# A change to a kernel

A Trainium2 kernel in raw Bass. Each change is traced through the code before it is run; then its result is given, and at the end why.

## The inputs

From the reference program:

~~~python
D_MODEL = 1024
BATCH = 1
SEQ = 256
DEPTH = 4
N_MIXERS = 3
HEAD_DIM = 64
N_HEADS = 12
MIX_WIDTH = N_HEADS * HEAD_DIM
N_MEM = 256
N_MEM_HEADS = 4
MEM_WIDTH = N_MEM_HEADS * HEAD_DIM
ROPE_DIM = HEAD_DIM // 4
ROPE_THETA = 500000.0
POS_OFFSET_RANGE = 8192
IDX_HEADS = 8
IDX_DIM = 64
TOPK_MAX = 256
QBLOCK_A = 64
DIL_PAIRS = ((128, 1), (512, 4), (2048, 16))
B_GROUP_HEADS = 4
B_V_DIM = MIX_WIDTH // B_GROUP_HEADS
MOBA_BLOCK = 256
MOBA_TOPK = 3
QBLOCK_C = 16
D_FF = -(-8 * D_MODEL // (3 * 256)) * 256
ALPHA = (2 * DEPTH) ** 0.25
BETA = (8 * DEPTH) ** -0.25
LN_EPS = 1e-5
WIDTH_A = 3 * MIX_WIDTH + IDX_HEADS * IDX_DIM + IDX_HEADS + IDX_DIM + MEM_WIDTH
WIDTH_BC = 3 * MIX_WIDTH + MEM_WIDTH
DEPTH_2 = 2
RW_HEADS = 8
RW_HEAD = 64
RW_DIM = RW_HEADS * RW_HEAD
RW_LORA_W = 64
RW_LORA_A = 64
RW_LORA_G = 128
RW_SPLITS = [RW_DIM, 2 * RW_DIM, 3 * RW_DIM, 3 * RW_DIM + RW_LORA_W,
             3 * RW_DIM + RW_LORA_W + RW_LORA_A]
SG_GROUPS = 4
SG_CHUNK = 128
def setup_inputs(seed=0):
    out = dict(first_inputs(seed))
    for name, value in second_inputs(seed + 1).items():
        if name != "x":
            out[name + "_2"] = value
    return out
def setup_inputs(seed=0):
    import zlib
    import numpy as np
    out = dict(_drawn_inputs(seed))
    spreads = {}
    factors = {'mem_ln_g': 8.0,
     'mem_ln_b': 5.239,
     'idx_kn_g': 6.04,
     'idx_kn_b': 8.0,
     'rw_w2_2': 8.0,
     'rw_a0_2': 2.786,
     'rw_k_k_2': 6.945,
     'rw_k_a_2': 4.851,
     'rw_gn_g_2': 8.0,
     'rw_gn_b_2': 8.0,
     'sg_ln_g_2': 8.0,
     'sg_ln_b_2': 8.0,
     'mla_q_norm_2': 8.0,
     'mla_kv_norm_2': 8.0,
     'moe_b_group_2': 8.0,
     'moe_b_expert_2': 8.0}
    for name, (base, spread) in spreads.items():
        noise = np.random.default_rng([zlib.crc32(name.encode()), seed]).standard_normal(out[name].shape)
        drawn = base * np.exp(spread * noise) if base else spread * noise
        out[name] = jnp.asarray(drawn.astype(out[name].dtype))
    for name, factor in factors.items():
        out[name] = (out[name] * factor).astype(out[name].dtype)
    return out
~~~

## The kernel

This version passes the check below. Parts that the changes do not touch are left out, as marked.

~~~python
import math
from contextlib import ExitStack, contextmanager
import numpy as np
import concourse.bass as bass
from concourse import mybir
ALU = mybir.AluOpType
ACT = mybir.ActivationFunctionType
AX = mybir.AxisListType
F32 = mybir.dt.float32
I32 = mybir.dt.int32
U32 = mybir.dt.uint32
P = 128
D = 1024
SEQ = 256
NT = SEQ // P
KD = D // P
# ... lines 17 to 44 left out
XA_HEADS = 4
XA_SCALE = (D // XA_HEADS) ** -0.5
# ... lines 47 to 54 left out
RING = 12
# ... lines 56 to 60 left out
def expert_slots(first, layer):
# ... lines 62 to 75 left out
    behind = [oldest[(count + n) % RING] for n in range(RING)]
    elsewhere = [s for s in cycle if s not in oldest][:rest - whole]
    last = behind[:rest - whole - len(elsewhere)] + elsewhere
# ... lines 79 to 95 left out
BC_CHUNKS = ((0, 512), (512, 512), (1024, 512), (2304, 256), (1536, 512), (2048, 256))
FIRST_CHUNKS = (((2304, 512), (2816, 328), (0, 512), (512, 512), (1024, 512), (1536, 512), (2048, 256)), BC_CHUNKS, BC_CHUNKS)
# ... lines 98 to 122 left out
        at, n = CONST_AT[name]
# ... lines 124 to 154 left out
class Tally:
    def __init__(self, sem, ahead=0):
# ... lines 157 to 159 left out
    def skip(self, k=1):
        self.n += k
    def next(self, k=1):
        self.n += k
        return self.value()
# ... lines 165 to 175 left out
    first = {t: t.n for t in per}
# ... lines 177 to 186 left out
def build(nc, A, out):
    ctx = ExitStack()
    with ctx:
# ... lines 190 to 202 left out
        arena = ctx.enter_context(nc.sbuf_tensor("arena", [P, ARENA], F32))
        spare = ctx.enter_context(nc.sbuf_tensor("spare", [P, 2, SLOT], F32))
        def at(offset, *dims):
            n = math.prod(dims)
            assert offset + n <= ARENA, (offset, dims)
            v = arena[:, offset:offset + n]
            if len(dims) == 1:
                return v
            names = "abcde"[:len(dims)]
            return v.rearrange(f"p ({' '.join(names)}) -> p {' '.join(names)}",
                               **dict(zip(names, dims)))
        xT = at(0, KD, SEQ)
        mixT = at(2048, KD, SEQ)
        memT = at(4096, KD, SEQ)
        PROJ = 6144
# ... lines 218 to 220 left out
        QKT = PROJ + NT * WIDTH_A
# ... lines 222 to 224 left out
        ATT = QKT + 21 * SEQ + NT * 512
# ... lines 226 to 239 left out
        x_sums = at(2048, 4, 4, P)
# ... lines 241 to 336 left out
        mla_p = at(ATT, NT, MLA_IN)
        mla_qpe = at(ATT + 1088, NT, MLA_HEADS, 2, 32)
        mla_tmp = at(ATT + 3200, 4, 256)
        mla_kpe = at(ATT + 4224, NT, 4, 32)
        rope2 = at(ATT + 4480, 64)
        mla_qr = at(ATT + 4608, NT, MLA_HEADS * 32)
        latentT = at(2304, 4, SEQ)
        xa_v = at(PROJ, NT, D)
        xa_qT = at(PROJ + 2048, KD, SEQ)
        second_memT = spare[:, 0, :].rearrange("p (k q) -> p k q", k=KD)
# ... lines 347 to 353 stand in the diff
        root_in, root_out, root_power = roots[:, 0:2, :], roots[:, 2:4, :], roots[:, 4, :]
# ... lines 355 to 375 left out
        proj_done = sem("proj_done")
# ... lines 377 to 381 left out
        smax_done, exp_done, p_done = sem("smax_done"), sem("exp_done"), sem("p_done")
# ... lines 383 to 396 left out
        chunk_first, chunk_copied = sem("chunk_first"), sem("chunk_copied")
        chunk_summed, chunk_middle = sem("chunk_summed"), sem("chunk_middle")
# ... lines 399 to 473 left out
        ffn_columns = []
# ... lines 475 to 480 stand in the diff
        def chunk_quarters(places):
# ... lines 482 to 485 left out
        def _(sp):
            free = Tally(slots_used, ahead=RING)
# ... lines 488 to 499 left out
            def load_chunk(w, c, n, per=4):
                K = w.shape[0]
# ... lines 502 to 713 left out
        def _(pe):
# ... lines 715 to 726 left out
            t_chunk = Tally(chunk_summed)
# ... lines 728 to 734 left out
            tr_items = [0]
# ... lines 736 to 768 left out
            def output_products(kind, stored, behind_first, xT_free, loads=(1, 1, 1, 1), free_slots=0, bank_read=None):
                rows = []
                sums, heads = row_sums(kind), head_sums(kind)
                slots = []
                projection_slots.append((slots, stored, xT_free))
                def part(u, n):
                    (w11, third), (w21, w22) = quarters(rows[u])
                    h11, h12, h21, h22 = head_quarters(kind, u)
                    first, second, fourth = sums[u]
# ... lines 778 to 821 left out
            def linear_by_tile(srcT, K, widths, between, told_apart=False):
                kt = K // P
                even_lin()
                head = []
                for i, n in enumerate(widths):
                    pair = 2 * (lin_items[0] % 2)
                    lin_items[0] += 1
                    if t_proj.due():
                        pe.wait_ge(proj_done, t_proj.value())
                    if i == 1:
                        pe.wait_ge(y_taken, t_taken.n)
                    w = [ring[:, slot(), 0:4 * n].rearrange("p (k n) -> p k n", k=4) for _ in range(kt // 4)]
                    for k in range(kt):
                        mm(lin[:, pair, 0:n], srcT[:, k, 0:P], w[k // 4][:, k % 4, :], start=k == 0, stop=k == kt - 1)
                    head.append((pair, n, w))
                between()
                await_transposes(1)
                for i, (pair, n, w) in enumerate(head):
                    for k in range(kt):
                        if i == 0 and k == 4:
                            await_transposes()
                        last = mm(lin[:, pair + 1, 0:n], srcT[:, k, P:2 * P], w[k // 4][:, k % 4, :], start=k == 0, stop=k == kt - 1)
                        if not told_apart:
                            if k % 4 == 3:
                                last.then_inc(slots_used, 1)
                        elif k == kt - 1:
# ... lines 848 to 854 stand in the diff
                lin_items[0] += 1
                if t_proj.due():
                    pe.wait_ge(proj_done, t_proj.value())
                for k0 in range(0, kt, per):
# ... lines 859 to 864 stand in the diff
                            last = mm(lin[:, pair + t, 0:n], srcT[:, k0 + k, t * P:(t + 1) * P], w[:, k, :],
                                      start=k0 + k == 0, stop=k0 + k == kt - 1)
                        if t == NT - 1:
                            last.then_inc(slots_used, 1)
                        if after_each is not None:
                            after_each()
            def linear(srcT, K, N, fresh=False):
                for c, n in chunks_of(N):
                    linear_chunk(srcT, K, n, None, fresh and c == 0)
# ... lines 874 to 910 left out
            def x_columns(t, free_slots=0):
                pe.wait_ge(ln_done, t_ln.next())
                for b in range(0, KD, 4):
                    transposes([x[:, t, (b + j) * P:(b + j + 1) * P] for j in range(4)], free_slots if b == 0 else 0)
            def await_transposes(but=0):
                pe.wait_ge(tr_done, tr_items[0] - but)
# ... lines 917 to 943 left out
            def attend_pairs(pairs, between=None, behind_logits=None, banks_free=None, behind_turns=None):
                base, count = pairs_done[0], len(pairs)
                pairs_done[0] += count
                def logits(i):
                    j = base + i
                    parts, _, causal_pair = pairs[i]
# ... lines 950 to 972 left out
                def values(i):
                    j = base + i
                    _, v, causal_pair = pairs[i]
# ... lines 976 to 994 left out
                pe.wait_ge(proj_done, t_proj.n + (1 if between is not None else 2))
# ... lines 996 to 1048 left out
            def ffn(second_tile=None):
# ... lines 1050 to 1055 left out
                def factors(u, n, j):
                    (w11, third), (w21, w22) = quarters(weights[u][j])
                    first, second, fourth = [weight_sums[:, u % 2, j, i, :, :] for i in range(3)]
# ... lines 1059 to 1110 left out
                def part(u, n):
                    (w11, third), (w21, w22) = quarters(rows[u])
                    h12, h21, h22, h11 = [hidden[:, u, i, :] for i in range(4)]
                    first, second, fourth = [hidden_sums[:, u, i, :] for i in range(3)]
# ... lines 1115 to 1144 left out
            def first_keys(between):
# ... lines 1146 to 1149 left out
                w = [ring[:, slot(), :].rearrange("p (k n) -> p k n", k=4) for _ in range(2)]
                for blk in range(4):
# ... lines 1152 to 1155 left out
                    for k in range(KD):
                        if blk == 0 and k % 4 == 0:
                            await_transposes(1 - k // 4)
# ... lines 1159 to 1172 stand in the diff
                a, b, c, d = banks_of_chunk(pair)
                bank = {1: a[:, 0, :], 2: a[:, 1, :], 6: b[:, 0, :], 4: b[:, 1, :], 5: c[:, 0, :], 7: c[:, 1, :], 3: d[:, 0, :]}
                def product(n):
                    w, moving = factors[n]
                    if by_columns:
                        for j in range(2):
                            for k in range(4):
                                last = mm(bank[n][:, j * P:(j + 1) * P], w[:, k, j * P:(j + 1) * P], moving[:, k, :], start=k == 0, stop=k == 3)
                    else:
# ... lines 1182 to 1194 stand in the diff
                product(4)
                for i, n in enumerate((7, 5, 6)):
                    if fresh:
                        pe.wait_ge(tokens_summed, summed + i + 1)
# ... lines 1199 to 1205 stand in the diff
            def mixer_ab():
                def held_chunk(n, per, t, w):
# ... lines 1208 to 1210 left out
                    if not w:
                        w += [ring[:, slot(), 0:per * n].rearrange("p (k n) -> p k n", k=per) for _ in range(KD // per)]
                    for k in range(KD):
                        last = mm(lin[:, t, 0:n], xT[:, k, t * P:(t + 1) * P], w[k // per][:, k % per, :], start=k == 0, stop=k == KD - 1)
# ... lines 1215 to 1272 left out
                parts = [slice(64 * e, 64 * e + 64) for e in range(2)]
# ... lines 1274 to 1483 left out
            def memory_attention(layer):
                def second_columns():
                    x_columns(1, 2)
                    if layer:
                        await_transposes()
                    ffn_columns.append(tr_items[0])
                if layer == 0:
# ... lines 1491 to 1499 stand in the diff
                    x_columns(0)
                    even_lin()
                    pe.wait_ge(y_taken, t_taken.n - 1)
                    for _ in memory_values(*half_bank()):
# ... lines 1504 to 1506 left out
                def first_scores():
# ... lines 1508 to 1515 stand in the diff
                        cross_turn(h + n)
# ... lines 1517 to 1551 left out
            def moe(layer):
# ... lines 1553 to 1586 left out
                slots, _ = expert_slots(place[0], layer)
# ... lines 1588 to 1607 left out
                def expert_parts(k):
                    parts = []
# ... lines 1610 to 1656 left out
                for i in range(ROUNDS):
                    if i == 1 and values_ahead(layer):
                        early_memory()
                    for gate_or_up in range(2):
                        for half in range(2):
# ... lines 1662 to 1665 left out
                            parts = expert_parts(4)
# ... lines 1667 to 1696 left out
                    for half in range(2):
# ... lines 1698 to 1700 left out
                        parts = expert_parts(2)
# ... lines 1702 to 1760 left out
            for layer in range(FIRST_LAYERS):
                kind = kind_of(layer)
                proj = projA if kind == 0 else projBC
                width = WIDTH_A if kind == 0 else WIDTH_BC
                widths = [n for _, n in FIRST_CHUNKS[kind]]
                if layer == 0:
                    memory_left = memory_columns()
                    for c, n in enumerate(widths[:3]):
                        linear_chunk(xT, D, n, (lambda: next(memory_left)) if c == 2 else None, c == 0)
                    hold(2)
                    for _ in memory_left:
                        pass
# ... lines 1773 to 1780 stand in the diff
                    transposes([mkv[:, t, b * P:(b + 1) * P] for b in range(2) for t in range(NT)])
                def sequence_head(b0):
                    transposes([proj[:, t, (b0 + b) * P:(b0 + b + 1) * P] for b in range(2) for t in range(NT)])
                def sequence_heads():
                    pe.wait_ge(rope_done, t_rope.next())
                    for b0 in range(0, 12, 2):
                        sequence_head(b0)
                        yield
# ... lines 1789 to 1831 left out
                if kind == 0:
# ... lines 1833 to 1839 left out
                    linear_chunk(xT, D, widths[3], lambda: next(scores_left))
                    memory_left = memory_heads_inside()
                    linear_chunk(xT, D, widths[4], lambda: next(memory_left, None))
                    heads_left = sequence_heads()
                    first_heads = heads_behind_first()
                    linear_chunk(xT, D, widths[5], lambda: next(first_heads))
                    linear_chunk(xT, D, widths[6], lambda: next(heads_left, None))
# ... lines 1847 to 1866 stand in the diff
                if kind == 1:
                    hold(1)
# ... lines 1869 to 1871 left out
                    first, last_values = attend_pairs(mem_pairs, behind_logits=lambda: unit_values(0, lin[:, 2:4, :], proj),
# ... lines 1873 to 1917 left out
        def _(act):
# ... lines 1919 to 1925 left out
            tr_items = [0]
            lin_items = [0]
            proj_items = [0]
# ... lines 1929 to 1933 left out
            def evacuate_chunks(K, chunks, dst):
                for lo, n in chunks:
                    act.wait_ge(slots_used, used.next(max(1, K // 512)))
                    pair = 2 * (lin_items[0] % 2)
                    lin_items[0] += 1
                    proj_items[0] += 1
                    nc.scalar.activation(dst[:, :, lo:lo + n], lin[:, pair:pair + 2, 0:n],
                                         ACT.Copy).then_inc(proj_done, 1)
            def evacuate_transposes(dst, rows=P, scale=1.0):
# ... lines 1943 to 1947 left out
                nc.scalar.activation(dst, trp[0:rows, b, 0:n].rearrange("p (a b) -> p a b", a=shape[1]),
                                     ACT.Copy, scale=scale).then_inc(tr_done, 1)
# ... lines 1950 to 1955 left out
            def attend_pairs(kinds, between=None):
                base, count = pairs_done[0], len(kinds)
                pairs_done[0] += count
                def exps(i, e):
# ... lines 1960 to 1963 left out
                    for t in range(NT):
                        c = logit_columns(t, causal_pair)
                        p = pair_P[j % 3][:, e, c]
                        last = nc.scalar.activation(p, p if causal_pair else logit_bank(j, e)[:, c], ACT.Exp, bias=pair_max[:, j % 3, e, t:t + 1],
                                                    scale=-1.0 if causal_pair else 1.0)
                    last.then_inc(pair_exps, 1)
                def turned(i, e):
# ... lines 1971 to 1975 left out
                    nc.scalar.activation(pair_PT[j % 2][:, e, 0:n], trp[:, e, 0:n], ACT.Copy).then_inc(pair_PT_done, 1)
# ... lines 1977 to 1992 left out
            def unit_turns(u):
                if u:
                    act.wait_ge(unit_summed, u)
                for e in range(2):
                    act.wait_ge(unit_turned, 2 * u + e + 1)
                    nc.scalar.activation(unit_PT[:, e, 0:384], trp[:, e, 0:384], ACT.Copy).then_inc(unit_PT_done, 1)
# ... lines 1999 to 2004 left out
            def cross_turned(h):
                act.wait_ge(pt_full, t_pt.next())
                nc.scalar.activation(PT[:, h % 2, :, :].rearrange("p k q -> p (k q)"), trp[:, h % 2, :],
                                     ACT.Copy).then_inc(pt_done, 1)
            def cross_outputs(h):
                for b in range(2):
                    act.wait_ge(pv_full, t_pv.next())
                    nc.scalar.activation(mixT[:, 2 * h + b, :], cross_bank(h, b), ACT.Copy).then_inc(pv_done, 1)
            def ffn(second_tile=None):
                def first_copies():
                    for u in range(FFN_UNITS):
                        act.wait_ge(first_products, t_first.next())
                        a = product_banks(u)[0]
                        nc.scalar.activation(first_part[:, u % 2, :, :], a[:, 0, :, :], ACT.Copy).then_inc(first_copied, 1)
# ... lines 2019 to 2030 left out
            def first_product(dst):
                act.wait_ge(pe_for_act, t_pe.next())
                nc.scalar.activation(dst, out_banks[1], ACT.Copy).then_inc(act_for_vec, 1)
            def mixer_ab():
# ... lines 2035 to 2042 left out
                def held_chunk(which, t):
# ... lines 2044 to 2047 left out
                    nc.scalar.activation(p_ab[:, t, lo:lo + n], lin[:, t, 0:n], ACT.Copy).then_inc(proj_done, 1)
                def shift(which):
                    lo, n = AB_MIXED[which]
                    dst = shifted[which]
                    act.wait_ge(proj_done, proj_items[0])
# ... lines 2053 to 2077 left out
                def shift_values(t):
                    lo, n = AB_VALUES
                    act.wait_ge(proj_done, proj_items[0])
# ... lines 2081 to 2100 left out
                for level in range(1, 6):
                    for t in range(NT):
                        act.wait_ge(t1_full, NT * (level - 1) + t + 1)
                        nc.scalar.activation(rw_T1[:, t, :, :].rearrange("p h k -> p (h k)"), lin[:, t, :], ACT.Copy).then_inc(t1_done, 1)
                for t in range(NT):
                    act.wait_ge(z_full, t + 1)
                    nc.scalar.activation(rw_Z[:, t, :], sco[:, t, :], ACT.Copy).then_inc(z_done, 1)
                def correction(t, e):
                    rs = slice(64 * e, 64 * e + 64)
                    act.wait_ge(sa_full, 2 * t + e + 1)
                    nc.scalar.activation(rw_SA[rs, :, :], lin[rs, 0:2, 256 * t:256 * t + 256], ACT.Copy, scale=-1.0).then_inc(sa_done, 1)
                correction(0, 0)
                act.wait_ge(wt_full, 1)
                for t in range(NT):
                    nc.scalar.activation(rw_WT[:, t, :].rearrange("p (a e s) -> p e a s", a=4, e=2),
                                         sco[:, :, 256 * t:256 * t + 256].rearrange("p e (a s) -> p e a s", a=4), ACT.Copy).then_inc(wt_done, 1)
                for t, e in ((0, 1), (1, 0), (1, 1)):
# ... lines 2118 to 2120 left out
                    nc.scalar.activation(rw_rS[rs, t, :].rearrange("p (a o d) -> p o a d", o=2, d=64),
                                         sco[rs, :, 256 * t:256 * t + 256].rearrange("p o (a d) -> p o a d", a=4), ACT.Copy).then_inc(rs_done, 1)
# ... lines 2123 to 2126 left out
            def evacuate_columns(dst, chunks, scale=1.0):
                for c in chunks:
                    act.wait_ge(slots_used, used.next(2))
                    pair = 2 * (lin_items[0] % 2)
                    lin_items[0] += 1
# ... lines 2132 to 2144 stand in the diff
                lin_items[0] += 1
                proj_items[0] += 1
                nc.scalar.activation(dst, lin[:, pair, :].rearrange("p (a b) -> p a b", a=2), ACT.Copy).then_inc(proj_done, 1)
            def mla():
                def evacuate_full(dst, scale=1.0):
# ... lines 2150 to 2152 left out
                    proj_items[0] += 1
# ... lines 2154 to 2156 left out
                    nc.scalar.activation(dst, src, ACT.Copy, scale=scale).then_inc(proj_done, 1)
# ... lines 2158 to 2168 left out
                for b in range(0, 8, 2):
                    evacuate_transposes(mlaT[:, 17 + b:19 + b, :], scale=96 ** -0.5)
# ... lines 2171 to 2173 left out
            def memory_attention(layer):
                even_lin()
# ... lines 2176 to 2186 stand in the diff
                    for n in range(2):
                        cross_turned(h + n)
# ... lines 2189 to 2193 left out
            def moe(layer):
                for t in range(NT):
                    tile_columns(xT, t)
# ... lines 2197 to 2206 left out
                def gathered():
                    for half in range(2):
                        act.wait_ge(tr_full, t_tr.next())
                        nc.scalar.activation(rowsT[:, 4 * half:4 * half + 4, :].rearrange("p a b -> p (a b)"), trp[:, banks[half], :],
                                             ACT.Copy).then_inc(tr_done, 1)
# ... lines 2212 to 2217 left out
                for i in range(ROUNDS):
                    if i == 1 and values_ahead(layer):
                        act.wait_ge(slots_used, used.next(2))
                        nc.scalar.activation(xa_kT[:, 0:4, :].rearrange("p (n a) b -> p n (a b)", n=2), lin[:, 2:4, :], ACT.Copy).then_inc(early_memory_done, 1)
                        act.wait_ge(slots_used, used.next(2))
                        nc.scalar.activation(xa_late_v, lin[:, 2:4, :], ACT.Copy).then_inc(early_memory_done, 1)
                    act.wait_ge(slots_used, used.next(2 * TOGETHER))
                    nc.scalar.activation(pair_silu, sco[:, 0, :], ACT.Silu).then_inc(silu_done, 1)
                    if i == 0 and values_ahead(layer):
                        nc.scalar.activation(xa_head_v[1], lin[:, 0, :].rearrange("p (t n) -> p t n", t=NT), ACT.Copy).then_inc(proj_done, 1)
                    used.skip(2 * TOGETHER)
                    act.wait_ge(tr_full, t_tr.next())
                    nc.scalar.activation(pair_hT.rearrange("p a b -> p (a b)"), trp[:, banks[0], :], ACT.Copy).then_inc(tr_done, 1)
                    act.wait_ge(tr_full, t_tr.next())
                    nc.scalar.activation(spreadT.rearrange("p a b -> p (a b)"), trp[:, banks[1], 0:NT * P], ACT.Copy).then_inc(tr_done, 1)
                    if i + 1 < ROUNDS:
                        gathered()
                    if i == ROUNDS - 1:
                        act.wait_ge(lin_full, t_lin.next())
                        nc.scalar.activation(pair_y[:, 0:512], lin[:, 0, :], ACT.Copy).then_inc(pair_out, 1)
                        act.wait_ge(slots_used, used.next(2 * TOGETHER))
                        nc.scalar.activation(pair_y[:, 512:D], lin[:, 1, :], ACT.Copy).then_inc(pair_out, 1)
                        break
                    act.wait_ge(slots_used, used.next(2 * TOGETHER))
                    nc.scalar.activation(pair_y, lin[:, 0:2, :].rearrange("p a b -> p (a b)"), ACT.Copy).then_inc(pair_out, 1)
# ... lines 2243 to 2247 left out
                with act.If(overflow):
                    for n in range(KD // 2):
                        act.wait_ge(rest_turned[layer], n + 1)
                        nc.scalar.activation(rest_xT[:, 2 * n:2 * n + 2, :].rearrange("p k q -> p (k q)"), trp[:, n % 2, :],
                                             ACT.Copy).then_inc(rest_columns[layer], 1)
# ... lines 2253 to 2256 left out
            columns(xT)
            for layer in range(FIRST_LAYERS):
                kind = kind_of(layer)
# ... lines 2260 to 2266 stand in the diff
                    used.skip(1)
                    tile_columns(memT, 1)
# ... lines 2269 to 2271 left out
                def memory_heads():
                    evacuate_transposes(qkT[:, 17:19, :], scale=DH ** -0.5)
                    evacuate_transposes(qkT[:, 19:21, :])
                def sequence_heads(blocks=range(0, 12, 2)):
                    for b in blocks:
                        evacuate_transposes(qkT[:, b:b + 2, :], scale=DH ** -0.5 if b < 6 else 1.0)
# ... lines 2278 to 2280 left out
                if kind == 0:
# ... lines 2282 to 2294 left out
                    evacuate_chunks(D, chunks[4:5], proj)
                    sequence_heads((0, 2, 4))
                    evacuate_chunks(D, chunks[5:6], proj)
                    sequence_heads((6, 8, 10))
# ... lines 2299 to 2304 stand in the diff
                    unit_exponents(0)
                    evacuate_chunks(D, chunks[4:5], proj)
                    unit_exponents(1)
                    last_chunk()
                    unit_turns(0)
                    attend_pairs(mem_pairs)
# ... lines 2311 to 2321 stand in the diff
                tile_columns(xT, 0)
                if layer + 1 < FIRST_LAYERS:
                    tile_columns(xT, 1)
# ... lines 2325 to 2327 left out
                else:
                    ffn(lambda: tile_columns(xT, 1))
                used.skip(1)
                columns(xT)
# ... lines 2332 to 2353 left out
        def _(pool):
# ... lines 2355 to 2380 left out
            def make_rows(matrix, sums):
                (w11, w12), (w21, w22) = [[q[:, 0, :] for q in both] for both in quarters(matrix)]
                first, second, fourth = sums
# ... lines 2384 to 2386 left out
                nc.gpsimd.tensor_tensor(fourth, w21, second, ALU.subtract).then_inc(rows_made, 1)
            def make_heads(quarter, sums):
                h11, h12, h21, h22 = quarter
                first, second, fourth = [sums[:, i, :] for i in range(3)]
# ... lines 2391 to 2393 left out
                nc.gpsimd.tensor_tensor(fourth, h12, second, ALU.subtract).then_inc(heads_made, 1)
# ... lines 2395 to 2423 left out
        def _(dve):
# ... lines 2425 to 2435 left out
            summed_chunks, chunk_slots = [0], []
# ... lines 2437 to 2446 left out
            def passed(n, loads=1):
                for _ in range(n):
                    ring_fill[place[0] % RING] += 16 * loads
                    place[0] += 1
                used.skip(n)
# ... lines 2452 to 2456 left out
            def ask_root(v, op, c, scale=None):
# ... lines 2458 to 2461 left out
                else:
                    V.tensor_scalar(root_in[:, b, 0:n], v, scale, c, ALU.mult, op).then_inc(root_asked, 1)
# ... lines 2464 to 2541 left out
            def add_groups(u):
                dve.wait_ge(unit_exps, u + 1)
                first, second, third = [[unit_P[u][:, :, unit_columns(t, g)] for t in range(NT)] for g in range(3)]
# ... lines 2545 to 2595 left out
            def cross_attention():
# ... lines 2597 to 2608 left out
                for h in range(0, XA_HEADS, 2):
                    for n in range(2):
                        maxima(h + n)
# ... lines 2612 to 2618 stand in the diff
                    for i, h in enumerate((0, 2, 1, 3, 4, 6, 5, 7)):
                        if i % 2 == 0:
                            dve.wait_ge(dots_done, t_dots.next())
                        prev = causal[:, t, :] if i == 0 else idx_score[:, t, :]
                        ins = V.scalar_tensor_tensor(idx_score[:, t, :], idx_relu[:, n % 2, i % 2, :], proj[:, t, 2816 + h:2817 + h], prev,
# ... lines 2624 to 2646 left out
            def sum_weights(matrices, firsts, seconds, fourths):
                parts = [quarters(w) for w in matrices]
# ... lines 2649 to 2671 left out
            def sum_hidden(units):
                h12, h21, h22, h11 = [hidden[:, units, i, :] for i in range(4)]
                first, second, fourth = [hidden_sums[:, units, i, :] for i in range(3)]
                V.tensor_tensor(first, h21, h22, ALU.add).then_inc(dve_step, 1)
                dve.wait_ge(dve_step, t_step.next())
                V.tensor_tensor(second, first, h11, ALU.subtract).then_inc(dve_step, 1)
# ... lines 2678 to 2684 stand in the diff
                    dve.wait_ge(slot_full[n], ring_fill[n] + 16)
# ... lines 2686 to 2692 stand in the diff
                V.tensor_tensor(w12, w22, w12, ALU.subtract)
# ... lines 2694 to 2700 stand in the diff
                    if len(dst.shape) == 3 and len(product.shape) == 2:
                        product, other = [v.rearrange("p (j s) -> p j s", j=2) for v in (product, other)]
                    if scale is None:
                        return V.tensor_tensor(dst, other, product, ALU.add)
                    return V.scalar_tensor_tensor(dst, product, scale, other, ALU.mult, ALU.add)
                dve.wait_ge(chunk_copied, t_chunk_copied.next())
                dve.wait_ge(slots_used, before + 1)
                add(parts[0][0], a[:, 1, :], chunk_copy)
                dve.wait_ge(chunk_middle, t_chunk_middle.next())
                add(chunk_common, b[:, 0, :], chunk_copy).then_inc(proj_done, 1)
                dve.wait_ge(proj_done, t_proj.next())
                add(chunk_pair, c, chunk_common.unsqueeze(1).to_broadcast([P, 2, 256])).then_inc(dve_step, 1)
                dve.wait_ge(dve_step, t_step.next())
                add(parts[1][1], c[:, 0, :], chunk_pair[:, 1, :])
                add(parts[1][0], b[:, 1, :], chunk_pair[:, 1, :])
                dve.wait_ge(slots_used, before + 2)
                add(parts[0][1], d[:, 0, :], chunk_pair[:, 0, :]).then_inc(proj_done, 1)
                t_proj.skip(1)
            def columns_of_chunk(dstT, c):
                return [[dstT[:, 4 * c + 2 * b:4 * c + 2 * b + 2, t * P:(t + 1) * P] for b in range(2)] for t in range(NT)]
            def rows_of_chunk(dst, lo):
                return [[dst[:, t, lo + 256 * b:lo + 256 * b + 256] for b in range(2)] for t in range(NT)]
            def sum_tokens(srcT=xT, sums=x_sums):
                dve.wait_ge(tr_done, ffn_columns.pop(0))
                (x11, x12), (x21, x22) = [[srcT[:, 4 * k:4 * k + 4, t * P:(t + 1) * P] for k in range(2)] for t in range(NT)]
                first, second, third, fourth = [sums[:, i, :, :] for i in range(4)]
                V.tensor_tensor(third, x11, x21, ALU.subtract).then_inc(tokens_summed, 1)
                V.tensor_tensor(first, x21, x22, ALU.add).then_inc(tokens_summed, 1)
                dve.wait_ge(tokens_summed, t_tokens.next(2))
                V.tensor_tensor(second, first, x11, ALU.subtract).then_inc(tokens_summed, 1)
                dve.wait_ge(tokens_summed, t_tokens.next())
                V.tensor_tensor(fourth, x12, second, ALU.subtract).then_inc(tokens_summed, 1)
                t_tokens.skip(1)
# ... lines 2734 to 3066 left out
            def route(layer):
# ... lines 3068 to 3100 left out
                e2, total, norm, first, second = [router[:, :, c:c + 1] for c in (11, 9, 12, 13, 14)]
# ... lines 3102 to 3116 left out
            def gate_columns():
                first, second = [router[:, :, c:c + 1] for c in (13, 14)]
# ... lines 3119 to 3274 left out
            for layer in range(FIRST_LAYERS):
                kind = kind_of(layer)
                proj = projA if kind == 0 else projBC
                n_chunks = len(FIRST_CHUNKS[kind])
                kv_ahead = int(layer > 0)
                def rotate_tiles(lo, hi):
                    for t in range(NT):
                        last = rotate(proj[:, t, lo:hi].rearrange("p (h d) -> p h d", d=DH), rope_cos[:, t, :], rope_sin[:, t, :], ROPE_HALF)
                        if t < NT - 1:
                            last.then_inc(dve_step, 1)
# ... lines 3285 to 3291 stand in the diff
                    dve.wait_ge(dve_step, t_step.next())
                    s = own_slot(2)
                    for t in range(NT):
                        ki = proj[:, t, 2824:2888]
                        V.tensor_scalar(proj[:, t, 2816:2824], proj[:, t, 2816:2824], (IDX_HEADS * DH) ** -0.5, None, ALU.mult)
# ... lines 3297 to 3313 left out
                    score_keys(proj)
                    dve.wait_ge(proj_done, t_proj.next(3 + 1 - kv_ahead))
                    rotate_tiles(0, 2 * MIX).then_inc(rope_done, 1)
# ... lines 3317 to 3326 stand in the diff
                else:
# ... lines 3328 to 3331 left out
                for loads in (2, 3, 3, 2) if kind == 1 else (1, 1, 1, 1):
                    passed(1, loads)
# ... lines 3334 to 3340 left out
            for layer in range(SECOND_LAYERS):
# ... lines 3342 to 3345 left out
                passed(4)
                if layer % 2 == 0:
                    add_and_normalise(ALPHA_2)
# ... lines 3349 to 3370 stand in the diff
                moe(layer)
_INS = ["x", "mem", "positions", "mem_ln_g", "mem_ln_b", "w_in_a", "idx_kn_g", "idx_kn_b", "w_in_b", "w_in_c", "w_mem_kv",
# ... lines 3373 to 3395 left out
~~~

## The check

Each version is built for the chip and then run in the instruction-level simulator with its race detector on. The run must end, and the outputs must be finite and agree with the reference within bounds. A version can fail by a data race, a semaphore race, a deadlock, NaN or inf, wrong values, a read of memory that it has not written, or a refusal by the build. The simulator fills memory that was never written with NaN and refuses most reads of bytes that still belong to an earlier tile. The race detector takes semaphore waits and drains, with what follows from them, as order. Queue order serves between TensorE's matmuls and transposes, except in the row-tile case below; on another engine it does not order a compute instruction's write after an earlier compute instruction's read, whatever the distance. It also counts as data races, when nothing orders them, two engines on one PSUM bank and 32-partition quadrant, reads included; two matmuls from different row tiles of one tiling mode into one bank and quadrant; and two Pool instructions in which different Q7 cores both read or both write the same 16 partitions, the cores being counted from each operand's start partition. A wait on an engine's compute instruction covers its earlier compute instructions. Most reads of SBUF or PSUM bytes last written under another tensor's name are refused, padding included.

## Change 1, to the kernel above

~~~diff
--- before.py
+++ after.py
@@ -347,7 +347,8 @@
         memory_sums = at(PROJ + 2048, 4, 4, P)
         chunk_sums = [at(offset, 3, 4, 256) for offset in (PROJ + 4096, EXTRA + (SUMS_PLACES[0] - RING) * SLOT)]
         CHUNK = EXTRA + (SUMS_PLACES[0] - RING) * SLOT + 3072
-        chunk_copy, chunk_common, chunk_pair = at(CHUNK, 256), at(CHUNK + 256, 256), at(CHUNK + 512, 2, 256)
+        second_chunk = (chunk_sums, at(CHUNK, 256), at(CHUNK + 256, 256), at(CHUNK + 512, 2, 256))
+        first_chunk = ([at(ATT, 3, 4, 256)] * 2, at(ATT + 5120, 256), at(ATT + 5376, 256), at(ATT + 5632, 2, 256))
         xa_kT = spare[:, 1, :].rearrange("p (k q) -> p k q", k=KD)
         xa_late_v = at(4096, NT, 512)
         xa_head_v = [xa_v[:, :, 0:256], at(5120, NT, 256)] + [xa_late_v[:, :, 256 * n:256 * n + 256] for n in range(2)]
@@ -475,6 +476,7 @@
         mixer_slots = {}
         projection_slots = []
         chunk_banks = []
+        in_seven = [(1, 2), (2, 2), (2, 4)]
         def banks_of_chunk(pair):
             other = 2 - pair
             return [lin[:, bank, :].rearrange("p (i n) -> p i n", i=2) for bank in (pair, pair + 1, other, other + 1)]
@@ -848,7 +850,7 @@
                             last.then_inc(lin_full, 1)
                         elif i == 1 and k == 0:
                             last.then_inc(slots_used, kt // 4)
-            def linear_chunk(srcT, K, n, after_each=None, fresh=False):
+            def linear_chunk(srcT, K, n, after_each=None, fresh=False, behind_seven=False):
                 kt = K // P
                 per = min(4, kt)
                 pair = 2 * (lin_items[0] % 2)
@@ -859,6 +861,8 @@
                     s = slot()
                     w = ring[:, s, 0:per * n].rearrange("p (k n) -> p k n", k=per)
                     for t in range(NT):
+                        if behind_seven and k0 == 0 and t == NT - 1:
+                            pe.wait_ge(proj_done, t_proj.n + 1)
                         if fresh and (k0 == 0 or t == NT - 1):
                             await_transposes(0 if k0 else (3, 1)[t])
                         for k in range(per):
@@ -1159,14 +1163,14 @@
                         last = mm(o, w[k // 4][:, k % 4, blk * P:(blk + 1) * P], second_memT[:, k, :], start=k == 0, stop=k == KD - 1)
                         if blk == 3 and k % 4 == 3:
                             last.then_inc(slots_used, 1)
-            def chunk_by_seven(srcT, sums, by_columns, fresh=False, behind_second=None):
+            def chunk_by_seven(home, srcT, sums, by_columns, fresh=False, behind={}):
                 pair = 2 * (lin_items[0] % 2)
                 lin_items[0] += 2
                 chunk_banks.append(pair)
                 if t_proj.due():
                     pe.wait_ge(proj_done, t_proj.value())
                 (w11, third), (w21, w22) = chunk_quarters([ring[:, slot(), :].rearrange("p (k n) -> p k n", k=4) for _ in range(2)])
-                first, second, fourth = [chunk_sums[(t_chunk.n + 1) % 2][:, i, :, :] for i in range(3)]
+                first, second, fourth = [home[0][(t_chunk.n + 1 + len(in_seven)) % 2][:, i, :, :] for i in range(3)]
                 tokens = [[srcT[:, 4 * k:4 * k + 4, t * P:(t + 1) * P] for k in range(2)] for t in range(NT)]
                 factors = {1: (w11, tokens[0][0]), 2: (w21, tokens[0][1]), 3: (w22, sums[:, 3, :, :]), 4: (fourth, tokens[1][1]),
                            5: (first, sums[:, 0, :, :]), 6: (second, sums[:, 1, :, :]), 7: (third, sums[:, 2, :, :])}
@@ -1182,13 +1186,15 @@
                         for k in range(4):
                             last = mm(bank[n], moving[:, k, :], w[:, k, :], start=k == 0, stop=k == 3)
                     return last
+                def behind_product(n):
+                    if n in behind:
+                        behind[n]()
                 summed = t_tokens.n
                 if fresh:
                     t_tokens.skip(4)
                 product(1)
                 product(2).then_inc(chunk_first, 1)
-                if behind_second is not None:
-                    behind_second()
+                behind_product(2)
                 if t_proj.due():
                     pe.wait_ge(proj_done, t_proj.value())
                 pe.wait_ge(chunk_summed, t_chunk.next())
@@ -1199,7 +1205,9 @@
                     last = product(n)
                     if n == 7:
                         last.then_inc(slots_used, 1)
-                last.then_inc(chunk_middle, 1)
+                    if n == 6:
+                        last.then_inc(chunk_middle, 1)
+                    behind_product(n)
                 if fresh:
                     pe.wait_ge(tokens_summed, summed + 4)
                 product(3).then_inc(slots_used, 1)
@@ -1491,9 +1499,9 @@
                     even_lin()
                     ffn_columns.append(tr_items[0])
                     first_keys(second_columns)
-                    chunk_by_seven(second_memT, memory_sums, True, True)
+                    chunk_by_seven(second_chunk, second_memT, memory_sums, True, True)
                     for _ in range(2):
-                        chunk_by_seven(second_memT, memory_sums, False)
+                        chunk_by_seven(second_chunk, second_memT, memory_sums, False)
                     await_transposes()
                 else:
                     await_transposes()
@@ -1508,8 +1516,8 @@
                     pe.wait_ge(proj_done, t_proj.n + 1)
                     for h in range(2):
                         cross_scores(h)
-                chunk_by_seven(xT, x_sums, True, True, second_columns if layer else None)
-                chunk_by_seven(xT, x_sums, True, False, first_scores)
+                chunk_by_seven(second_chunk, xT, x_sums, True, True, {2: second_columns} if layer else {})
+                chunk_by_seven(second_chunk, xT, x_sums, True, False, {2: first_scores})
                 first = t_pv.n + 4
                 for h in range(0, XA_HEADS, 2):
                     for n in range(2):
@@ -1773,8 +1781,15 @@
                     linear(memT, D, 512, True)
                 else:
                     await_transposes()
-                    linear_by_tile(xT, D, widths[:2], lambda: x_columns(1, 1))
-                    linear_chunk(xT, D, widths[2])
+                    def second_tile_columns():
+                        x_columns(1, 1)
+                        if (kind, 2) in in_seven:
+                            ffn_columns.append(tr_items[0])
+                    linear_by_tile(xT, D, widths[:2], second_tile_columns)
+                    if (kind, 2) in in_seven:
+                        chunk_by_seven(first_chunk, xT, x_sums, False, True)
+                    else:
+                        linear_chunk(xT, D, widths[2])
                 qm = width - MEM_HEADS * DH
                 def memory_heads():
                     transposes([proj[:, t, qm + b * P:qm + (b + 1) * P] for b in range(2) for t in range(NT)])
@@ -1847,20 +1862,20 @@
                     pe.wait_ge(dots_done, t_dots.n + 2)
                     last_chunk = None
                 elif kind == 1:
-                    linear_chunk(xT, D, widths[3])
+                    linear_chunk(xT, D, widths[3], None, False, True)
                     for _ in sequence_heads():
                         pass
                     pe.wait_ge(proj_done, t_proj.n + 2)
                     memory_heads()
                     score_units()
                 else:
-                    linear_chunk(xT, D, widths[3])
+                    linear_chunk(xT, D, widths[3], None, False, True)
                     memory_ready = t_proj.n + 2
                     heads_left = heads_inside()
                     next(heads_left)
-                    linear_chunk(xT, D, widths[4], lambda: next(heads_left, None))
+                    chunk_by_seven(first_chunk, xT, x_sums, False, False, {n: lambda: next(heads_left, None) for n in (2, 7, 6)})
                     def last_chunk():
-                        linear_chunk(xT, D, widths[5])
+                        linear_chunk(xT, D, widths[5], None, False, True)
                 await_transposes()
                 pairs, mem_pairs = first_block_pairs(kind, proj)
                 t_taken.skip(NT)
@@ -2132,13 +2147,13 @@
                     proj_items[0] += 1
                     nc.scalar.activation(dst[:, 4 * c:4 * c + 4, :].rearrange("p a b -> p (a b)"),
                                          lin[:, pair:pair + 2, :].rearrange("p a b -> p (a b)"), ACT.Copy, scale=scale).then_inc(proj_done, 1)
-            def first_of_chunk(scale=1.0):
+            def first_of_chunk(home, scale=1.0):
                 pair = 2 * (lin_items[0] % 2)
                 lin_items[0] += 2
                 proj_items[0] += 2
                 used.skip(2)
                 act.wait_ge(chunk_first, t_chunk_first.next())
-                nc.scalar.activation(chunk_copy, banks_of_chunk(pair)[0][:, 0, :], ACT.Copy, scale=scale).then_inc(chunk_copied, 1)
+                nc.scalar.activation(home[1], banks_of_chunk(pair)[0][:, 0, :], ACT.Copy, scale=scale).then_inc(chunk_copied, 1)
             def evacuate_half(dst):
                 act.wait_ge(slots_used, used.next())
                 pair = 2 * (lin_items[0] % 2)
@@ -2176,11 +2191,11 @@
                 if layer == 0:
                     evacuate_columns(xa_kT, (0,))
                     for _ in range(3):
-                        first_of_chunk()
+                        first_of_chunk(second_chunk)
                 else:
                     evacuate_half(xa_head_v[0])
                 for _ in range(2):
-                    first_of_chunk(XA_SCALE)
+                    first_of_chunk(second_chunk, XA_SCALE)
                 for h in range(2):
                     cross_exponents(h)
                 for h in range(0, XA_HEADS, 2):
@@ -2260,7 +2275,11 @@
                 proj = projA if kind == 0 else projBC
                 chunks = FIRST_CHUNKS[kind]
                 even_lin()
-                evacuate_chunks(D, chunks[:3 if layer else 2], proj)
+                if (kind, 2) in in_seven:
+                    evacuate_chunks(D, chunks[:2], proj)
+                    first_of_chunk(first_chunk)
+                else:
+                    evacuate_chunks(D, chunks[:3 if layer else 2], proj)
                 if layer == 0:
                     tile_columns(memT, 0)
                     evacuate_chunks(D, chunks[2:3], proj)
@@ -2299,6 +2318,7 @@
                     last_chunk()
                     attend_pairs(mem_pairs + [True] * (HEADS // 2))
                 elif kind == 1:
+                    act.wait_ge(proj_done, proj_items[0])
                     evacuate_chunks(D, chunks[3:4], proj)
                     sequence_heads()
                     memory_heads()
@@ -2311,11 +2331,14 @@
                     unit_turns(1)
                     used.skip(1)
                 else:
+                    act.wait_ge(proj_done, proj_items[0])
                     evacuate_chunks(D, chunks[3:4], proj)
-                    sequence_heads((0, 2, 4, 6))
+                    sequence_heads((0, 2))
+                    first_of_chunk(first_chunk)
+                    sequence_heads((4, 6))
                     memory_heads()
                     sequence_heads((8, 10))
-                    evacuate_chunks(D, chunks[4:5], proj)
+                    act.wait_ge(proj_done, proj_items[0])
                     attend_pairs(mem_pairs + [True] * (HEADS // 2), last_chunk)
                 first_product(out_first)
                 used.skip(4 + 1)
@@ -2612,7 +2635,7 @@
                     for n in range(2):
                         normalised(h + n)
                     if h == 0:
-                        add_chunk(columns_of_chunk(xa_qT, 1), XA_SCALE)
+                        add_chunk(second_chunk, columns_of_chunk(xa_qT, 1), XA_SCALE)
             def score_keys(proj):
                 n = 0
                 for t in range(NT):
@@ -2678,7 +2701,7 @@
                 V.tensor_tensor(h21, h11, h21, ALU.subtract)
                 dve.wait_ge(dve_step, t_step.next())
                 V.tensor_tensor(fourth, h12, second, ALU.subtract)
-            def sum_chunk(ahead=0):
+            def sum_chunk(home, ahead=0):
                 s = [(place[0] + ahead) % RING, (place[0] + ahead + 1) % RING]
                 chunk_slots.append(used.n + ahead)
                 for n in s:
@@ -2686,7 +2709,7 @@
                 if not ahead:
                     passed(2)
                 (w11, w12), (w21, w22) = chunk_quarters([ring[:, n, :].rearrange("p (k n) -> p k n", k=4) for n in s])
-                first, second, fourth = [chunk_sums[(summed_chunks[0] + 1) % 2][:, i, :, :] for i in range(3)]
+                first, second, fourth = [home[0][(summed_chunks[0] + 1 + len(in_seven)) % 2][:, i, :, :] for i in range(3)]
                 summed_chunks[0] += 1
                 V.tensor_tensor(first, w12, w11, ALU.subtract).then_inc(dve_step, 1)
                 dve.wait_ge(dve_step, t_step.next())
@@ -2694,7 +2717,8 @@
                 V.tensor_tensor(second, w22, first, ALU.subtract).then_inc(dve_step, 1)
                 dve.wait_ge(dve_step, t_step.next())
                 V.tensor_tensor(fourth, w21, second, ALU.subtract).then_inc(chunk_summed, 1)
-            def add_chunk(parts, scale=None):
+            def add_chunk(home, parts, scale=None):
+                _, chunk_copy, chunk_common, chunk_pair = home
                 a, b, c, d = banks_of_chunk(chunk_banks.pop(0))
                 before = chunk_slots.pop(0)
                 def add(dst, product, other):
@@ -3285,7 +3309,9 @@
                             dve.wait_ge(dve_step, t_step.next())
                     return last
                 if layer > 0:
-                    passed(2 * 3)
+                    passed(2 * 2)
+                    if kind == 0:
+                        passed(2)
                 if kind == 0:
                     dve.wait_ge(proj_done, t_proj.next(kv_ahead + 2))
                     rotate_tiles(2304, 2816).then_inc(dve_step, 1)
@@ -3317,10 +3343,23 @@
                     t_proj.skip(2)
                     select_keys()
                 else:
-                    dve.wait_ge(proj_done, t_proj.next(kv_ahead + 3))
+                    t_proj.skip(kv_ahead + 2)
+                    sum_tokens()
+                    sum_chunk(first_chunk)
+                    add_chunk(first_chunk, rows_of_chunk(proj, FIRST_CHUNKS[kind][2][0]))
+                    dve.wait_ge(proj_done, t_proj.n)
                     rotate_tiles(0, 2 * MIX).then_inc(rope_done, 1)
-                    t_proj.skip(3)
-                passed(2 * (n_chunks - 3))
+                    if (kind, 4) in in_seven:
+                        passed(2)
+                        t_proj.skip(1)
+                        sum_chunk(first_chunk)
+                        add_chunk(first_chunk, rows_of_chunk(proj, FIRST_CHUNKS[kind][4][0]))
+                        t_proj.skip(1)
+                        passed(2)
+                    else:
+                        t_proj.skip(3)
+                if kind != 2:
+                    passed(2 * (n_chunks - 3))
                 mem_masks, mem_blocks = [None] * (MEM_HEADS // 2), [6, 7]
                 if kind != 1:
                     attend_pairs(mem_masks + [dsa_mask if kind == 0 else causal] * (HEADS // 2), mem_blocks + list(range(HEADS // 2)))
@@ -3349,22 +3388,22 @@
                     passed(1 + 2)
                     t_proj.skip(1)
                     sum_tokens(second_memT, memory_sums)
-                    sum_chunk()
-                    sum_chunk()
-                    add_chunk(columns_of_chunk(xa_kT, 1))
-                    sum_chunk()
-                    add_chunk(rows_of_chunk(xa_v, 0))
+                    sum_chunk(second_chunk)
+                    sum_chunk(second_chunk)
+                    add_chunk(second_chunk, columns_of_chunk(xa_kT, 1))
+                    sum_chunk(second_chunk)
+                    add_chunk(second_chunk, rows_of_chunk(xa_v, 0))
                     sum_tokens()
-                    sum_chunk()
-                    add_chunk(rows_of_chunk(xa_v, 512))
+                    sum_chunk(second_chunk)
+                    add_chunk(second_chunk, rows_of_chunk(xa_v, 512))
                 else:
-                    sum_chunk(2)
+                    sum_chunk(second_chunk, 2)
                     add_products_and_normalise(ALPHA_2, mla_first, mla_third, mla_common, mla_second)
                     passed(1 + 2)
                     t_proj.skip(1)
                     sum_tokens()
-                sum_chunk()
-                add_chunk(columns_of_chunk(xa_qT, 0), XA_SCALE)
+                sum_chunk(second_chunk)
+                add_chunk(second_chunk, columns_of_chunk(xa_qT, 0), XA_SCALE)
                 cross_attention()
                 passed(4)
                 add_and_normalise(ALPHA_2)
~~~

### Trace

1. The hunks in order.
- `first_chunk` is new: sums at ATT..ATT+3072, copy at +5120, common at +5376, pair at +5632..+6144. The old places become `second_chunk`.
- `in_seven` lists (1,2), (2,2), (2,4).
- `linear_chunk` gains `behind_seven`, a wait on `proj_done` before the second token tile.
- `chunk_by_seven` takes a home and a dictionary of hooks; the parity of its sums is shifted by three; `chunk_middle` is tied to product 6.
- PE: chunk 2 of kinds 1 and 2, and chunk 4 of kind 2, become seven products in the `lin` banks.
- ACT: `first_of_chunk(home)`, new waits on `proj_done`, and in kind 2 `first_of_chunk` between turns (0, 2) and (4, 6).
- DVE: `sum_chunk` and `add_chunk` take a home; the slot and `proj_done` counts of the projection phase are rewritten. The second layers pass `second_chunk`.

2. Addresses. WIDTH_A = 3144, so QKT = 6144 + 6288 = 12432. ATT = 12432 + 5376 + 1024 = 18832. The 1024 words in front of ATT are the size of one NT × 512 tile, so ATT begins after them. The largest offset used is ATT+6144, and `at` asserts the arena bound. `x_sums` is 2048..4096, the room of `mixT`. Attention fills `mixT` only after its PE products, and those follow the seven products in the queue, so reads of `x_sums` come first.

3. Parity of the sums. Does the second part still find its old buffers? Before it, three chunks have been counted, so (3+1+3)%2 = 1, as (0+1)%2 was. PE reads `t_chunk.n` before its `next()`, and DVE reads `summed_chunks[0]` before its increment, so they agree. In `first_chunk` both entries are one buffer. Its second fill follows `add_chunk`, which waits `slots_used` for `before + 2`, that is for product 3, the last reader. Closed.

4. Ring slots on DVE. Kind 1: 4 + 2 (`sum_chunk`) + `2 * (6 - 3)` = 12, which is six chunks of two. Kind 2: 4 + 2 + 2 + 2 + 2 = 12, and the `kind != 2` guard drops the old six. Kind 0 above layer 0: 4 + 2, as before. On PE the seven products increment `slots_used` once at product 7 and once at product 3, the two that `linear_chunk` gave. ACT skips two. The slot freed at product 7 holds w11 and w12, used by products 1 and 7; its DVE sums precede `chunk_summed`. Closed.

5. `proj_done` counts, taking the memory projection ahead as item 1. Kind 1: c0 = 2, c1 = 3, seven = 4 and 5, c3 = 6, c4 = 7, c5 = 8. DVE skips `kv_ahead + 2` = 3, waits for 4 after its own common write, skips to 5, waits for 5, then skips 3 to reach 8. Kind 2: the same to 5, c3 = 6, seven = 7 and 8, c5 = 9. DVE skips one to 6, `add_chunk` waits for 7 and goes to 8, and the last skip gives 9. Both agree.

6. Two engines increment `proj_done`. Can an ACT increment stand in for a DVE one? DVE's first increment follows `chunk_copied`, which ACT attaches after evacuating c0 and c1; that wait covers the earlier increments. ACT's c3 increment follows `act.wait_ge(proj_done, proj_items[0])`, so it follows both of DVE's. In kind 2 `first_of_chunk` comes after c3, so 6 precedes 7, and the wait before `attend_pairs` puts c5 after 8. The increments form one chain. No semaphore race here.

7. Banks, kind 2. `even_lin` starts c0 on pair 0 and c1 on pair 2. The seven products take pair 0: a = 0, b = 1, c = 2, d = 3. Their first due waits for c0 and the second, before product 4, for c1. c3 has index 4, pair 0. Its due waits for item 4, the common sum, which follows both reads of bank a. Bank b is read again for `parts[1][0]`. The new wait for `t_proj.n + 1` = 5 stands before tile 1, the writer of bank 1. The next seven has index 5: a = 2, b = 3, c = 0, d = 1. It waits for 5, then for 6 (c3 evacuated), before touching banks 0 and 1. c5 has index 7, pair 2: bank 2 after 7, bank 3 after 8. ACT adds 2 to `lin_items` too and reads the same banks. No collision follows here.

8. Kind 1 has one seven, so its parity moves: c3 on pair 0, c4 on pair 2, c5 on pair 0, formerly 2, 0, 2. `unit_values(0, lin[:, 2:4, :], proj)` names fixed banks. Does it meet a chunk? `attend_pairs` has `pe.wait_ge(proj_done, t_proj.n + 2)` for a call with no `between`, which covers all items; where the hook runs against it is left out. The banks of the unit scores, and whether `even_lin` precedes the next memory projection, are left out too. PE, ACT and `chunk_banks` stay consistent among themselves. This stays an unseen risk.

9. Tokens. `second_tile_columns` appends `tr_items[0]` after tile 1's transposes; `sum_tokens` pops in program order. PE sets `summed` and skips four; DVE advances 2 + 1 + 1. Products 7, 5, 6, 3 wait for third, first, second, fourth in the order DVE writes them. Product 1 needs tile 0 only, and the columns were awaited inside `linear_by_tile`. The second seven of kind 2 reuses the sums without `fresh`. Closed.

10. Same-engine reuse on DVE. `chunk_pair` is read by three adds, the last incrementing `proj_done`; `dve.wait_ge(proj_done, t_proj.n)` covers them before `rotate_tiles` and before the second fill. `chunk_common` is covered by the `dve_step` wait. `chunk_copy` is rewritten by ACT only after its wait for item 5. The second `sum_chunk` overwrites ATT after `rotate`, whose scratch is left out; the homes leave ATT+3072..5120 untouched. The places of `row_sums` are left out as well. No printed line shows an overlap.

11. Deadlock in kind 2. ACT does c3, turns (0, 2), `first_of_chunk`, turns (4, 6), memory turns, turns (8, 10). PE calls `next(heads_left)` once before the products and three times inside, four in all against five before. If each call issues a pair of turns, 4 × 2 = 8 groups match ACT's 2 + 2 + 2 + 2. The body of `heads_inside` is left out, but ACT's split after two groups fits this reading. Before `chunk_first`, PE then needs only ACT work that precedes `first_of_chunk`. `rope_done` comes from DVE after the first `add_chunk`, which depends on nothing later. No cycle appears.

12. Operands. `rows_of_chunk` gives [128, 256] slices; each add has one PSUM input and one SBUF input, which the Trainium skill's PSUM page allows on VectorE (at most one tensor input from PSUM). `chunk_pair` matches bank c at [128, 2, 256]. PE output of 256 fp32 is half a bank, and the two groups in a bank run one after the other, so a second start does not hurt a finished sum. `memory_ready` = 4 + 2 = 6 is still c3. The wait in `attend_pairs` with `between` gives 8 if it follows c5, the end of the seven chunk.

13. Weighing. The riskiest new access is c3's write to bank b after the seven products, closed by `pe.wait_ge(proj_done, t_proj.n + 1)`. All visible counts, semaphores and banks agree. What remains is hidden: fixed `lin` banks under the moved parity of kind 1, and scratch inside ATT. Either would show as a data race. The forecast is a pass.

Verdict before the run: it passes the check (chance of passing: 66 in 100).

### Result

The version passed the check. It also gave the right result on a Trainium2 chip.

## Why change 1 passed

A near version failed with a data race:

~~~text
RaceCondition: Single-core race (core 0)
READ(arena) without proper synchronization with prior op WRITE(arena) which is Activation instruction #477, but this READ is only synchronized with Activation instructions through #475.
Prior Instruction I-12994 : ACT Activation wait:S[smax_done]>=1 out=[dt.float32@arena_set+10240:[[25600, 128], [1, 256]], dt.float32@small_set+68:[[128, 128], [1, 1]]] in=[dt.float32@sco_set:[[1024, 128], [1, 256]], dt.float32@small_set+64:[[128, 128], [1, 1]], 1, 0] func=ActivationFunctionType.Exp 
[cut]
~~~

From that version to this one:

~~~diff
--- before.py
+++ after.py
@@ -1171,5 +1171,5 @@
                     pe.wait_ge(proj_done, t_proj.value())
                 (w11, third), (w21, w22) = chunk_quarters([ring[:, slot(), :].rearrange("p (k n) -> p k n", k=4) for _ in range(2)])
-                first, second, fourth = [home[0][(t_chunk.n + len(in_seven)) % 2][:, i, :, :] for i in range(3)]
+                first, second, fourth = [home[0][(t_chunk.n + 1 + len(in_seven)) % 2][:, i, :, :] for i in range(3)]
                 tokens = [[srcT[:, 4 * k:4 * k + 4, t * P:(t + 1) * P] for k in range(2)] for t in range(NT)]
                 factors = {1: (w11, tokens[0][0]), 2: (w21, tokens[0][1]), 3: (w22, sums[:, 3, :, :]), 4: (fourth, tokens[1][1]),
@@ -2710,5 +2710,5 @@
                     passed(2)
                 (w11, w12), (w21, w22) = chunk_quarters([ring[:, n, :].rearrange("p (k n) -> p k n", k=4) for n in s])
-                first, second, fourth = [home[0][(summed_chunks[0] + len(in_seven)) % 2][:, i, :, :] for i in range(3)]
+                first, second, fourth = [home[0][(summed_chunks[0] + 1 + len(in_seven)) % 2][:, i, :, :] for i in range(3)]
                 summed_chunks[0] += 1
                 V.tensor_tensor(first, w12, w11, ALU.subtract).then_inc(dve_step, 1)
~~~

The change could most easily have broken in the second layers, which it barely touches. Three new chunks in the first layers advance `t_chunk.n` and `summed_chunks[0]` by 3, so every later choice between the two `chunk_sums` buffers would flip.

The index `(t_chunk.n + 1 + len(in_seven)) % 2`, with its DVE twin, cancels this. The second part's first chunk gets (3+1+3)%2 = 1, as (0+1)%2 gave. The last query chunk of its first layer, count 7, gets 1, the buffer in EXTRA; the next layer's, count 9, also gets 1.

The near version lacks the `+ 1`: count 7 gives 0, the buffer at PROJ + 4096 = 10240. Its message prints an ACT Exp writing `arena_set+10240`, 256 elements from `sco_set`, after `smax_done`. That is the start of this buffer's `first`. PE runs `first_scores` after product 2, so the first exponents can be written while product 5 has yet to read `first`.

The message does not print the reader; PE's product 5 is likely. The rule comes from the message: a read needs synchronisation with the prior write. Here the exponents are written into the start of that buffer, and the parity kept the last query chunk's sums out of it; counts 4, 6 and 8 still use it. On the new side, the homes in ATT, bank reuse and the `proj_done` counts also held in the run.

The trace in hindsight. The forecast was right. Step 3 decided it: the parity is recounted correctly, though without saying what lies at 10240. Step 13 ranks another access, c3's write to bank b, as the riskiest.

False: step 3, "product 3, the last reader". Product 3 multiplies `w22` by `sums[:, 3, :, :]`; the chunk-sum buffer is read by products 4, 5 and 6. The wait still covers them, as product 3 is issued after them on PE.

Steps 5, 7 and 12 rest on Tally's left-out body; step 11 on the unseen `heads_inside`. The pass settles step 8's doubt about `lin[:, 2:4, :]` under the moved parity, and step 10's about scratch in ATT, for the simulator run; the chip result was correct too.

To carry over. When new work advances a counter that selects alternating buffers, recompute the parity for its later users and check which other engine writes the buffer they would move to.
